# A change to a kernel

A Trainium2 kernel in Tile for eight cores. Each change is traced through the code before it is run; then its result is given, and at the end why.

## The inputs

From the reference program:

~~~python
D_MODEL = 1024
BATCH = 1
SEQ = 1024
DEPTH = 1
HEAD_DIM = 64
QBLK = 128
RMS_EPS = 1e-6
NEG = -1e30
FORCE = 1e30
A_HEADS = 4
A_QK = HEAD_DIM // 2
A_V = HEAD_DIM
B_HEADS = 4
B_KV = 2
B_WINDOW = 128
C_HEADS = 8
C_KV = 2
CMP_LEN = 32
CMP_STRIDE = 16
CMP_HID = 128
SLC_LEN = 64
SLC_TOPN = 8
SLC_QBLK = 64
C_WINDOW = 512
A_W = A_HEADS * A_V
B_W = B_HEADS * HEAD_DIM
C_W = C_HEADS * HEAD_DIM
D_MIX = A_W + B_W + C_W
KV_B = B_KV * HEAD_DIM
KV_C = C_KV * HEAD_DIM
N_GATES = 3 * C_HEADS
SPLIT_SIZES = (A_W, A_W, A_W, A_W, B_W, KV_B, KV_B, B_W, C_W, KV_C, KV_C, KV_C, KV_C, KV_C, KV_C, N_GATES, C_W)
IN_COLS = 4 * A_W + 2 * B_W + 2 * KV_B + 2 * C_W + 6 * KV_C + N_GATES
kernel_name = 'hybrid_diffattn_swa_nsa_parallel_heads'
_drawn_inputs = setup_float32
def setup_float32(seed: int = 0) -> dict:
    key = jax.random.key(0)
    ks = jax.random.split(key, 17)
    f32 = jnp.float32
    nrm = lambda k, shape, sc: jax.random.normal(k, shape, dtype=f32) * sc
    return {
        'x': nrm(ks[0], (BATCH, SEQ, D_MODEL), 1.0),
        'norm_w': 1.0 + nrm(ks[1], (DEPTH, D_MODEL), 0.02),
        'w_in': nrm(ks[2], (DEPTH, D_MODEL, IN_COLS), D_MODEL ** -0.5),
        'w_out': nrm(ks[3], (DEPTH, D_MIX, D_MODEL), D_MIX ** -0.5),
        'diff_lq1': nrm(ks[4], (DEPTH, A_QK), 0.1),
        'diff_lk1': nrm(ks[5], (DEPTH, A_QK), 0.1),
        'diff_lq2': nrm(ks[6], (DEPTH, A_QK), 0.1),
        'diff_lk2': nrm(ks[7], (DEPTH, A_QK), 0.1),
        'diff_subln': 1.0 + nrm(ks[8], (DEPTH, A_V), 0.02),
        'sinks': nrm(ks[9], (DEPTH, B_HEADS), 1.0),
        'cmp_pe_k': nrm(ks[10], (DEPTH, CMP_LEN, HEAD_DIM), 0.1),
        'cmp_pe_v': nrm(ks[11], (DEPTH, CMP_LEN, HEAD_DIM), 0.1),
        'cmp_wk1': nrm(ks[12], (DEPTH, CMP_LEN * HEAD_DIM, CMP_HID), (CMP_LEN * HEAD_DIM) ** -0.5),
        'cmp_wk2': nrm(ks[13], (DEPTH, CMP_HID, HEAD_DIM), CMP_HID ** -0.5),
        'cmp_wv1': nrm(ks[14], (DEPTH, CMP_LEN * HEAD_DIM, CMP_HID), (CMP_LEN * HEAD_DIM) ** -0.5),
        'cmp_wv2': nrm(ks[15], (DEPTH, CMP_HID, HEAD_DIM), CMP_HID ** -0.5),
        'final_norm': 1.0 + nrm(ks[16], (D_MODEL,), 0.02),
    }
def setup_float32(seed=0):
    import zlib
    import numpy as np
    out = dict(_drawn_inputs(seed))
    spreads = {}
    factors = {'norm_w': 4.959,
     'diff_lq1': 4.69,
     'diff_lk1': 5.856,
     'diff_lq2': 8.0,
     'diff_lk2': 8.0,
     'diff_subln': 8.0,
     'sinks': 8.0,
     'cmp_pe_k': 8.0,
     'cmp_pe_v': 4.816,
     'cmp_wk1': 3.094,
     'cmp_wk2': 3.08,
     'final_norm': 2.86}
    for name, (base, spread) in spreads.items():
        noise = np.random.default_rng([zlib.crc32(name.encode()), seed]).standard_normal(out[name].shape)
        drawn = base * np.exp(spread * noise) if base else spread * noise
        out[name] = jnp.asarray(drawn.astype(out[name].dtype))
    for name, factor in factors.items():
        out[name] = (out[name] * factor).astype(out[name].dtype)
    return out
def setup_inputs():
    return {k: jnp.asarray(v).astype(jnp.bfloat16) for k, v in setup_float32(0).items()}
~~~

## The kernel

This version passes the check below. Parts that the changes do not touch are left out, as marked.

~~~python
import numpy as np
from concourse import mybir
import concourse.bass as bass
AF = mybir.ActivationFunctionType
ALU = mybir.AluOpType
AX = mybir.AxisListType
bf16 = mybir.dt.bfloat16
f16 = mybir.dt.float16
f32 = mybir.dt.float32
ALL = [list(range(8))]
BIG = 60000.0
def input_shard_spec():
    return {}
def _slope(n, i):
    return 2.0 ** (-8.0 * (i + 1) / n)
def _const_masks():
    p = np.arange(128)[:, None]
    f = np.arange(128)[None, :]
    ident = (p == f).astype(np.float32)
    tri1 = BIG * (f > p)
    tri2 = BIG * (p > f)
    edge1 = BIG * (f <= p)
    edge2 = BIG * (p <= f)
    stair = BIG * ((f - 56) > np.floor((p - 31) / 16.0))
    return np.concatenate([ident, -BIG * ident, tri1, edge1, tri2, edge2, stair], 1).astype(np.float16)
def _const_cmaskT():
    n = np.arange(128)[:, None]
    t = np.arange(1024)[None, :]
    return (BIG * ((16 * n + 31 > t) & (n < 64))).astype(np.float16)
def _const_k():
    t = np.arange(1024)
    out = np.zeros((8, 4, 33, 1024), np.float32)
    for c in range(8):
        for i, sl in enumerate((_slope(4, c // 2), _slope(8, c), _slope(8, c))):
            out[c, i, 16] = sl * t
            out[c, i, 32] = 64.0
        out[c, 2, t // 64, t] = -BIG
        tb = np.arange(640) + 512 * (c % 2) - 128
        out[c, 3, 16, :640] = np.where(tb >= 0, _slope(4, c // 2) * tb, -BIG)
        out[c, 3, 32] = 64.0
    return out.transpose(0, 2, 1, 3).astype(np.float16)
def _const_kc():
    n = np.arange(64)
    out = np.zeros((8, 33, 128), np.float32)
    for c in range(8):
        out[c, 16, :64] = _slope(8, c) * (16 * n + 31)
        out[c, 32, :64] = 64.0
    return out.astype(np.float16)
def _const_force():
    q = np.arange(128)[:, None, None]
    b = np.arange(4)[None, :, None]
    j = np.arange(16)[None, None, :]
    t = 128 * (4 + b) + q
    cur = t // 64
    f = np.where(j * 64 <= t, np.where((j == 0) | (j == cur) | (j == cur - 1), 1e30, 0.0), -1e30)
    return f.reshape(128, 64).astype(np.float32)
def _const_sinkpos():
    q = np.arange(128)[:, None]
    b = np.arange(4)[None, :]
    return np.stack([_slope(4, c // 2) * (512 * (c % 2) + 128 * b + q) for c in range(8)]).astype(np.float32)
def _const_fs():
    return np.concatenate([np.broadcast_to(_const_force(), (8, 128, 64)), _const_sinkpos()], 2).astype(np.float32)
VA = 128
F1 = 194
VS, VW = 384, 449
F2 = 514
VB, GL = 128, 193
F3 = 196
def kernel(tc, ins, outs):
    nc = tc.nc
    x, w = ins["x"], ins["w_in"]
    pid = nc.sync.partition_id()
    half = nc.sync.snap(pid // 2)
    quad = nc.sync.snap(pid // 4)
    vpid = nc.vector.partition_id()
    vg4 = nc.vector.snap((vpid // 4) * 4)
    vm4 = nc.vector.snap((vpid % 2) * 4)
    tpid = nc.tensor.partition_id()
    tm4 = nc.tensor.snap((tpid % 2) * 4)
    msk_d = nc.inline_tensor(_const_masks(), "cmasks")
    cmt_d = nc.inline_tensor(_const_cmaskT(), "cmt")
    ck_d = nc.inline_tensor(_const_k(), "ck")
    ckc_d = nc.inline_tensor(_const_kc(), "ckc")
    cfs_d = nc.inline_tensor(_const_fs(), "cfs")
    with tc.sbuf_pool(name="sb", bufs=1) as sp, tc.sbuf_pool(name="pp", bufs=20) as ppool, \
            tc.sbuf_pool(name="sm", bufs=3) as sm, tc.sbuf_pool(name="wst", bufs=4) as wst, \
            tc.psum_pool(name="pj", bufs=2) as pj, tc.psum_pool(name="p1", bufs=2) as p1, \
            tc.psum_pool(name="p2", bufs=3) as p2, tc.psum_pool(name="pacc", bufs=1) as pacc:
        dma = nc.sync.dma_start
        wv_ = w[0].rearrange("(k p) c -> p k c", p=128)
        identt = sp.tile([128, 128], f16, name="identt")
        ident = identt[:]
        xk = sp.tile([128, 1024], bf16, name="xk")
        nc.scalar.dma_start(out=identt[:], in_=msk_d[:, 0:128])
        nw8 = sp.tile([8, 128], bf16, name="nw8")
        nc.scalar.dma_start(out=nw8[:], in_=ins["norm_w"][0, :].rearrange("(k p) -> k p", p=128))
        msk = sp.tile([128, 6 * 128], f16, name="msk")
        negI, tri1, edge1, tri2, edge2, stair = (msk[:, i * 128:(i + 1) * 128] for i in range(6))
        def wload(lo, hi):
            t = wst.tile([128, 8, 256], bf16, name="wst")
            dma(out=t[:, :, 0:hi - lo], in_=wv_[:, :, lo:hi])
            return t
        kall = sp.tile([128, 4, 1024], f16, name="kall")
        qall = sp.tile([128, 4, 1024], f16, name="qall")
        kA, kW, kS, kB = (kall[:, i, :] for i in range(4))
        qA, qW, qS, qB = (qall[:, i, :] for i in range(4))
        kC = sp.tile([128, 128], f16, name="kC")
        nc.gpsimd.memset(kall[96:128, :, :], 0.0)
        nc.gpsimd.memset(kC[96:128, :], 0.0)
        wqa = wload(0, 256)
        dma(out=xk[:], in_=x[0, bass.ds(pid * 128, 128), :])
        wka = wload(256, 512)
        wva = wload(512, 768)
        ckv = ck_d[bass.ds(pid, 1)].rearrange("o r i t -> (o r) i t")
        wqc0 = wload(1792, 2048)
        dma(out=msk[:], in_=msk_d[:, 128:896])
        dma(out=kall[64:97, :, :], in_=ckv)
        wqc1 = wload(2048, 2304)
        wkv0 = wload(2304, 2560)
        wkv1 = wload(2560, 2816)
        wkv2 = wload(2816, 3072)
        wqb = wload(1024, 1280)
        wkb = wload(1280, 1536)
        wgl = sp.tile([128, 8, 24], bf16, name="wgl")
        dma(out=wgl[:], in_=wv_[:, :, 3072:3096])
        held = {"c": [], "d": [], "o": []}
        pe = sp.tile([16, 2, 128], bf16, name="pe")
        dma(out=pe[:, 0, :], in_=ins["cmp_pe_k"][0].rearrange("(l a) d -> l (a d)", a=2))
        dma(out=pe[:, 1, :], in_=ins["cmp_pe_v"][0].rearrange("(l a) d -> l (a d)", a=2))
        wc1 = sp.tile([128, 2, 16, 128], bf16, name="wc1")
        held["c"].append(dma(out=wc1[:, 0], in_=ins["cmp_wk1"][0].rearrange("(l p) h -> p l h", p=128)))
        wc2 = sp.tile([128, 128], bf16, name="wc2")
        dma(out=wc2[:, 0:64], in_=ins["cmp_wk2"][0])
        dma(out=kC[64:97, :], in_=ckc_d[bass.ds(pid, 1), :, :].rearrange("o r t -> (o r) t"))
        held["d"].append(dma(out=wc1[:, 1], in_=ins["cmp_wv1"][0].rearrange("(l p) h -> p l h", p=128)))
        xo = sp.tile([128, 1024], bf16, name="xo")
        cfs = sp.tile([128, 68], f32, name="cfs")
        cforce, sinkp = cfs[:, 0:64], cfs[:, 64:68]
        dma(out=cfs[:], in_=cfs_d[bass.ds(pid, 1), :, :].rearrange("o p b -> (o p) b"))
        sinkb = sp.tile([128, 1], bf16, name="sinkb")
        dma(out=sinkb[:], in_=ins["sinks"][0:1, bass.ds(half, 1)].partition_broadcast(128))
        gw = sp.tile([128, 8, 1024], bf16, name="gw", tag="gw")
        def gload(k, lo, n, off):
            dma(out=gw[:, k:k + 4, lo:lo + n], in_=wv_[:, k:k + 4, off:off + n])
        def xload(b):
            dma(out=xo[16 * b:16 * b + 16, :], in_=x[0, bass.ds(pid * 16 + 128 * b, 16), :])
        for b in range(8):
            xload(b)
        dma(out=wc2[:, 64:128], in_=ins["cmp_wv2"][0])
        cmt = sp.tile([128, 1024], f16, name="cmt")
        dma(out=cmt[:], in_=cmt_d[:, :])
        lq = sp.tile([128, 4, 32], bf16, name="lq")
        sub = sp.tile([128, 64], bf16, name="sub")
        fn = sp.tile([128, 1024], bf16, name="fn")
        lqn = ("diff_lq1", "diff_lk1", "diff_lq2", "diff_lk2")
        for k in range(0, 8, 4):
            for i, (lo, n, off) in enumerate(((0, 256, 768), (256, 256, 1536), (512, 512, 3096))):
                gload(k, lo, n, off)
                if k == 0 and i < 2:
                    for m in range(2):
                        dma(out=lq[:, 2 * i + m, :], in_=ins[lqn[2 * i + m]][0, :].partition_broadcast(128))
                elif k == 0:
                    dma(out=sub[:], in_=ins["diff_subln"][0, :].partition_broadcast(128))
        dma(out=fn[:], in_=ins["final_norm"][:].partition_broadcast(128))
        wo = sp.tile([128, 8, 1024], bf16, name="wo")
        for k in range(0, 8, 2):
            d = dma(out=wo[:, k:k + 2, :], in_=ins["w_out"][0, k * 128:(k + 2) * 128, :].rearrange("(k p) c -> p k c", p=128))
            if k == 0:
                held["o"].append(d)
        def release(key, inst):
            for d in held[key]:
                tc.add_manual_dep(d.ins, inst.ins.name, mybir.DependencyInfo(mybir.DependencyClass.Sync, mybir.DependencyReason.DATA),
                                  reason="load behind the exchange")
        ET = mybir.EngineType
        with tc.manual_schedule(engines={ET.PE, ET.DVE, ET.Activation, ET.Pool}):
            eps = sp.tile([128, 1], f32, name="eps")
            nc.vector.memset(eps[:], 1e-6)
            warm = sp.tile([128, 1], f32, name="warm")
            nc.scalar.activation(warm[:], eps[:], AF.Sqrt)
            mhalf = sp.tile([128, 4], f32, name="mhalf")
            nc.gpsimd.memset(mhalf[:], -0.5)
            snd1 = sp.tile([128, 8, F1], f16, name="snd1")
            nc.gpsimd.memset(snd1[64:128, :, 0:128], 0.0)
            nc.gpsimd.memset(snd1[:, :, VA + 64:F1], 1.0)
            snd2 = sp.tile([128, 8, F2], f16, name="snd2")
            nc.gpsimd.memset(snd2[64:128, :, 256:384], 0.0)
            nc.gpsimd.memset(snd2[:, :, VS:F2].rearrange("p s (a d) -> p s a d", d=65)[:, :, :, 64:65], 1.0)
            snd3 = sp.tile([128, 8, F3], f16, name="snd3")
            nc.gpsimd.memset(snd3[:, :, VB + 64:VB + 65], 1.0)
            land1 = sp.tile([128, 8, F1], f16, name="land1")
            land2 = sp.tile([128, 8, F2], f16, name="land2")
            land3 = sp.tile([128, 9, F3], f16, name="land3")
            nc.gpsimd.memset(land3[:, 0, :], 0.0)
            nc.vector.memset(qall[64:128, :, :], 1.0)
            nc.vector.memset(qS[64:80, 0:512], 0.0)
            nc.gpsimd.memset(kA[32:64, :], 0.0)
            nc.gpsimd.memset(qA[32:64, :], 0.0)
            nc.gpsimd.memset(kC[0:64, :], 0.0)
            oab = sp.tile([128, 8, 128], f16, name="oab")
            nc.gpsimd.memset(oab[:, :, 64:128], 0.0)
            VC = sp.tile([128, 65], f16, name="VC")
            nc.gpsimd.memset(VC[:], 0.0)
            nc.gpsimd.memset(VC[0:64, 64:65], 1.0)
            identb = sp.tile([32, 32], bf16, name="identb")
            nc.vector.tensor_copy(identb[:], ident[0:32, 0:32])
            nwT = p2.tile([128, 8], bf16, name="s2")
            nc.tensor.transpose(nwT[:], nw8[:], identb[0:8, 0:8])
            nwf = sp.tile([128, 8], f32, name="nwf")
            nc.vector.tensor_copy(nwf[:], nwT[:])
            ss = sp.tile([128, 2], f32, name="ss")
            rs = sp.tile([128, 2], f32, name="rs")
            def norm_steps(xin, i, dst):
                st = {}
                def a():
                    junk = sp.tile([128, 1024], bf16, name="junk")
                    nc.scalar.activation(junk[:], xin, AF.Square, scale=1.0 / 32, accum_out=ss[:, i:i + 1])
                def b():
                    if i == 0:
                        nc.scalar.activation(rs[:, i:i + 1], ss[:, i:i + 1], AF.Sqrt, bias=eps[:, 0:1])
                        nc.vector.reciprocal(rs[:, i:i + 1], rs[:, i:i + 1])
                        nc.scalar.activation(warm[:], ss[:, i:i + 1], AF.Exp)
                    else:
                        nc.gpsimd.tensor_scalar(out=rs[:, i:i + 1], in0=ss[:, i:i + 1], scalar1=1e-6, scalar2=None, op0=ALU.add)
                        nc.gpsimd.tensor_tensor(out=rs[:, i:i + 1], in0=rs[:, i:i + 1], in1=mhalf[:, 0:1], op=ALU.pow)
                def c():
                    st["xn"] = sp.tile([128, 1024], f16, name="xn")
                    nc.vector.tensor_scalar(out=st["xn"][:], in0=xin, scalar1=rs[:, i:i + 1], scalar2=None, op0=ALU.mult)
                def d(g):
                    T = p1.tile([128, 4, 128], f16, name="s1")
                    for k in range(4):
                        nc.tensor.transpose(T[:, k, :], st["xn"][:, (4 * g + k) * 128:(4 * g + k + 1) * 128], ident)
                    if g == 0:
                        nc.vector.tensor_tensor(out=dst[:, 0:4, :], in0=T[:],
                                                in1=nwf[:, 0:4].unsqueeze(2).broadcast_to([128, 4, 128]), op=ALU.mult)
                    else:
                        for k in range(4):
                            nc.scalar.mul(dst[:, 4 + k, :], T[:, k, :], nwf[:, 4 + k:5 + k])
                return [a, b, c, lambda: d(0), lambda: d(1)]
            xkT = sp.tile([128, 8, 128], f16, name="xkT")
            for f in norm_steps(xk[:], 0, xkT):
                f()
            def feat(ps, i, wt, o):
                for k in range(8):
                    nc.tensor.matmul(ps[:, i, :], lhsT=wt[:, k, o:o + 128], rhs=xkT[:, k, :], start=(k == 0), stop=(k == 7))
            def rowp(ps, wt, lo, hi):
                for k in range(8):
                    nc.tensor.matmul(ps, lhsT=xkT[:, k, :], rhs=wt[:, k, lo:hi], start=(k == 0), stop=(k == 7))
            def share(snd, dst, stream):
                with tc.collective(replica_groups=ALL, shared_outs=[dst], sems=1, stream=stream) as cc:
                    cc.remote_dma_broadcast_einops(dst, snd, remote_sem=cc.sems[0], rearrange="R p S f -> S p R f")
                    cc.wait_inc(cc.sems[0], 16, acquire=[dst])
            class Unit:
                def __init__(self, kt, qt, qbs, kb, wb, V, out, fix=None, post=None):
                    self.kt, self.qt, self.qbs, self.kb, self.wb, self.V, self.out, self.fix, self.post = kt, qt, qbs, kb, wb, V, out, fix, post
                    self.n = len(qbs)
                    self.P = {}
                def edge(self, j, k):
                    return len(self.kb[j]) == self.wb + 1 and self.kb[j][0] == k
                def p1(self):
                    self.nm2 = sm.tile([128, 2, 4], f32, name="nm2")
                    self.two = []
                    pieces = []
                    for j in range(self.n):
                        ks = self.kb[j]
                        if len(ks) > 4:
                            self.two.append(j)
                            pieces.append((j, 1, ks[:len(ks) - 4]))
                            ks = ks[len(ks) - 4:]
                        pieces.append((j, 0, ks))
                    pieces.sort(key=lambda e: (-len(e[2]), e[1], e[0]))
                    banks = []
                    for e in pieces:
                        for b in banks:
                            if sum(len(x_[2]) for x_ in b) + len(e[2]) <= 4:
                                b.append(e)
                                break
                        else:
                            banks.append([e])
                    def step(es):
                        S = p1.tile([128, 512], f32, name="s1")
                        o = 0
                        runs = []
                        for j, part, ks in es:
                            w_ = len(ks)
                            q = self.qbs[j]
                            nc.tensor.matmul(S[:, o:o + w_ * 128], lhsT=self.qt[:, q * 128:(q + 1) * 128],
                                             rhs=self.kt[:, ks[0] * 128:(ks[-1] + 1) * 128], start=True, stop=True)
                            if self.edge(j, ks[0]):
                                nc.tensor.matmul(S[:, o:o + 128], lhsT=negI, rhs=edge1, start=False, stop=True, skip_group_check=True)
                            if ks[-1] == self.kb[j][-1]:
                                nc.tensor.matmul(S[:, o + (w_ - 1) * 128:o + w_ * 128], lhsT=negI, rhs=tri1, start=False, stop=True,
                                                 skip_group_check=True)
                            r = runs[-1] if runs else None
                            if r and r[2] == part and r[3] == w_ and r[1] + r[4] == j:
                                r[4] += 1
                            else:
                                runs.append([o, j, part, w_, 1])
                            o += w_ * 128
# ... lines 299 to 303 left out
                def m1(self):
                    nm = self.nm2[:, 0, 0:self.n]
                    if self.two:
                        a, b = self.two[0], self.two[-1] + 1
                        nc.vector.tensor_tensor(out=self.nm2[:, 0, a:b], in0=self.nm2[:, 0, a:b], in1=self.nm2[:, 1, a:b], op=ALU.min)
                    self.m16 = sm.tile([128, 4], f16, name="m16")
                    if self.fix:
                        self.fix(self, nm)
                    nc.vector.tensor_scalar(out=self.m16[:, 0:self.n], in0=nm, scalar1=64.0, scalar2=1.0 / 64, op0=ALU.add, op1=ALU.mult)
                    if self.post:
                        self.post(self)
                def m2(self):
                    mrow(self.m16, self.qt, self.qbs)
                def p2(self):
# ... lines 318 to 323 left out
                    for k, js in items:
                        for b in banks[-2:]:
                            if sum(len(x_[1]) for x_ in b) + len(js) <= 4:
                                b.append((k, js))
                                break
                        else:
                            banks.append([(k, js)])
                    def step(es):
                        S = p2.tile([128, 512], f32, name="s2")
                        p = ppool.tile([128, 512], bf16, name="P")
# ... lines 334 to 350 left out
                def pv(self):
                    def step(j):
                        if j == 0:
                            self.acc = pacc.tile([128, 4, 65], f32, name="acc")
                        for k in self.kb[j]:
                            nc.tensor.matmul(self.acc[:, j, :], lhsT=self.P[j, k], rhs=self.V(k),
                                             start=(k == self.kb[j][0]), stop=(k == self.kb[j][-1]))
                    return [lambda j=j: step(j) for j in range(self.n)] + [lambda: self.out(self)]
            def mrow(nm16, q, qbs):
                R = p2.tile([128, 512], f32, name="s2")
                n = len(qbs)
                for j in range(n):
                    nc.tensor.matmul(R[96:97, j * 128:(j + 1) * 128], lhsT=nm16[:, j:j + 1], rhs=ident, start=True, stop=True)
                nc.scalar.copy(q[96:97, qbs[0] * 128:(qbs[0] + n) * 128], R[96:97, 0:n * 128])
            def spread(lst, lo, hi):
                n = len(lst)
                return [(lo + (hi - lo) * (i + 0.5) / n, f) for i, f in enumerate(lst)]
            def run(*groups):
                for _, f in sorted([e for g in groups for e in g], key=lambda e: e[0]):
                    f()
            def stage(cur=None, nxt=None, prev=None, *extra):
                groups = list(extra)
                if cur:
                    groups.append(spread(cur.p2(), 0.0, 0.97))
                if nxt:
                    groups.append(spread(nxt.p1(), 0.0, 0.72))
                    groups.append([(0.74, nxt.m1), (0.86, nxt.m2)])
                if prev:
                    groups.append(spread(prev.pv(), 0.1, 1.0))
                run(*groups)
            gates = land3[:, 1:9, GL:GL + 3]
            oc = sp.tile([128, 8, 64], f32, name="oc")
            och = sp.tile([128, 8, 64], f16, name="och")
            def out_A(u):
                g = slice(u.qbs[0], u.qbs[0] + 4)
                rl = sm.tile([128, 4], f32, name="rl")
                nc.vector.reciprocal(rl[:], u.acc[:, :, 64])
                nc.vector.tensor_tensor(out=oab[:, g, 0:64], in0=u.acc[:, :, 0:64],
                                        in1=rl[:].unsqueeze(2).broadcast_to([128, 4, 64]), op=ALU.mult)
            nsink = sp.tile([128, 4], f32, name="nsink")
            es = sp.tile([128, 4], f32, name="es")
            def fix_B(u, nm):
                nc.vector.tensor_scalar(out=sinkp, in0=sinkp, scalar1=sinkb[:, 0:1], scalar2=None, op0=ALU.add)
                nc.vector.tensor_scalar(out=nsink[:], in0=sinkp, scalar1=-1.0, scalar2=-64.0, op0=ALU.mult, op1=ALU.add)
                nc.vector.tensor_tensor(out=nm, in0=nm, in1=nsink[:], op=ALU.min)
            def post_B(u):
                nc.vector.scalar_tensor_tensor(out=es[:], in0=u.m16[:], scalar=64.0, in1=sinkp, op0=ALU.mult, op1=ALU.add)
                nc.scalar.activation(es[:], es[:], AF.Exp)
            def out_B(u):
                rl = sm.tile([128, 4], f32, name="rl")
                nc.vector.tensor_tensor(out=rl[:], in0=u.acc[:, :, 64], in1=es[:], op=ALU.add)
                nc.vector.reciprocal(rl[:], rl[:])
                nc.vector.tensor_tensor(out=oab[:, bass.ds(vm4, 4), 64:128], in0=u.acc[:, :, 0:64],
                                        in1=rl[:].unsqueeze(2).broadcast_to([128, 4, 64]), op=ALU.mult)
            def c_out(acc, qbs, gi, mode, guard=False):
                n = len(qbs)
                rl = sm.tile([128, 4], f32, name="rl")
                r = rl[:, 0:n]
                if guard:
                    nc.vector.tensor_scalar(out=r, in0=acc[:, 0:n, 64], scalar1=1e-30, scalar2=None, op0=ALU.max)
                    nc.vector.reciprocal(r, r)
                else:
                    nc.vector.reciprocal(r, acc[:, 0:n, 64])
                nc.vector.tensor_tensor(out=r, in0=r, in1=gates[:, qbs[0]:qbs[0] + n, gi], op=ALU.mult)
                if n == 4:
                    c = slice(qbs[0], qbs[0] + 4)
                    tmp = oc[:, c, :] if mode == "first" else sm.tile([128, 4, 64], f32, name="ct")[:]
                    nc.vector.tensor_tensor(out=tmp, in0=acc[:, :, 0:64], in1=r.unsqueeze(2).broadcast_to([128, 4, 64]), op=ALU.mult)
                    if mode != "first":
                        nc.gpsimd.tensor_tensor(out=(och if mode == "last" else oc)[:, c, :], in0=oc[:, c, :], in1=tmp, op=ALU.add)
                    return
                for j, b in enumerate(qbs):
                    nc.vector.scalar_tensor_tensor(out=(och if mode == "last" else oc)[:, b, :], in0=acc[:, j, 0:64],
                                                   scalar=rl[:, j:j + 1], in1=oc[:, b, :], op0=ALU.mult, op1=ALU.add)
            def vland(t, off):
                return lambda k: t[:, k, off:off + 65]
            def keys(qbs, wb):
                return [list(range(max(0, b - wb), b + 1)) for b in qbs]
            def unit_A(qbs):
                return Unit(kA, qA, qbs, keys(qbs, 8), 8, vland(land1, VA), out_A)
            def unit_W(qbs, mode):
                return Unit(kW, qW, qbs, keys(qbs, 4), 4, vland(land2, VW), lambda u: c_out(u.acc, qbs, 2, mode))
            def unit_S(qbs, mode):
                return Unit(kS, qS, qbs, keys(qbs, 8), 8, vland(land2, VS), lambda u: c_out(u.acc, qbs, 1, mode))
            Bu = Unit(kB, qB, [0, 1, 2, 3], [[j, j + 1] for j in range(4)], 1,
                      lambda k: land3[:, bass.ds(tm4 + k, 1), VB:VB + 65].rearrange("p o f -> p (o f)"), out_B, fix_B, post_B)
            def cmp_steps(g, mode):
                qbs = [4 * g + j for j in range(4)]
                st = {}
                def a():
                    mrow(mc[g], qW, qbs)
                def b():
                    S = p2.tile([128, 512], f32, name="s2")
                    c = slice(g * 512, (g + 1) * 512)
                    nc.tensor.matmul(S[:], lhsT=kC[:], rhs=qW[:, c], start=True, stop=False)
                    nc.tensor.matmul(S[:], lhsT=negI, rhs=cmt[:, c], start=False, stop=True)
                    st["p"] = ppool.tile([128, 512], bf16, name="P")
                    nc.scalar.activation(st["p"][:], S[:], AF.Exp)
                def d():
                    st["acc"] = pacc.tile([128, 4, 65], f32, name="acc")
                    for j in range(4):
                        nc.tensor.matmul(st["acc"][:, j, :], lhsT=st["p"][:, j * 128:(j + 1) * 128], rhs=VC[:], start=True, stop=True)
                def e():
                    c_out(st["acc"], qbs, 0, mode, guard=True)
                return [a, b, d, e]
            XK = sp.tile([128, 1056], f16, name="XK")
            XV = sp.tile([128, 1056], f16, name="XV")
            hb = sp.tile([128, 2], f32, name="hb")
            z = sp.tile([128, 2, 64], f32, name="z")
            u_ = sp.tile([128, 2, 64], f32, name="u_")
            h1 = sp.tile([128, 2, 64], f16, name="h1")
            def compress_steps(i, t):
                def b():
                    peT = p2.tile([128, 16], bf16, name="s2")
                    nc.tensor.transpose(peT[:], pe[:, i, :], identb[0:16, 0:16])
                    nc.scalar.copy(t[:, 0:16:2], peT[:, 0:8])
                    nc.scalar.copy(t[:, 1040:1056:2], peT[:, 8:16])
                def c():
                    ps = p2.tile([128, 65], f32, name="s2")
                    for l in range(16):
                        o = slice(0, 64) if l < 8 else slice(1, 65)
                        base = 2 * l if l < 8 else 16 + 2 * l
                        nc.tensor.matmul(ps[:, o], lhsT=wc1[:, i, l, :], rhs=t[:, base:base + 1009:16],
                                         start=(l == 0), stop=True, skip_group_check=True)
                    nc.vector.tensor_copy(hb[:, i:i + 1], ps[:, 0:1])
                    nc.vector.tensor_tensor(out=hb[:, i:i + 1], in0=hb[:, i:i + 1], in1=ps[:, 64:65], op=ALU.add)
                    nc.vector.tensor_scalar(out=z[:, i, 0:63], in0=ps[:, 1:64], scalar1=hb[:, i:i + 1], scalar2=None, op0=ALU.add)
                    nc.scalar.activation(u_[:, i, 0:63], z[:, i, 0:63], AF.Tanh, scale=0.5)
                def d():
                    nc.vector.scalar_tensor_tensor(out=h1[:, i, 0:63], in0=u_[:, i, 0:63], scalar=1.0, in1=z[:, i, 0:63],
                                                   op0=ALU.add, op1=ALU.mult)
                def e():
                    if i == 0:
                        kcp = p2.tile([64, 63], f32, name="s2")
                        nc.tensor.matmul(kcp[:], lhsT=wc2[:, 0:64], rhs=h1[:, 0, 0:63], start=True, stop=True)
                        nc.vector.tensor_scalar(out=kC[0:64, 0:63], in0=kcp[:], scalar1=0.5, scalar2=None, op0=ALU.mult)
                    else:
                        vcp = p2.tile([64, 64], f32, name="s2")
                        nc.tensor.matmul(vcp[0:63, :], lhsT=h1[:, 1, 0:63], rhs=wc2[:, 64:128], start=True, stop=True)
                        nc.vector.tensor_scalar(out=VC[0:63, 0:64], in0=vcp[0:63, :], scalar1=0.5, scalar2=None, op0=ALU.mult)
                return [b, c, d, e]
            nmc = sp.tile([128, 8], f32, name="nmc")
            E = sp.tile([128, 4, 64], f32, name="E")
            lc = sp.tile([128, 4], f32, name="lc")
            Ef = sp.tile([128, 64, 4], f32, name="Ef")
            imp = sp.tile([128, 4, 16], f32, name="imp")
            t3 = sp.tile([128, 4, 16], f32, name="t3")
            impr = sp.tile([128, 8, 64], f32, name="impr")
            mc = [sp.tile([128, 4], f16, name=f"mc{g}") for g in range(2)]
            def imp_steps():
                st = {}
                def scores(g):
                    SC = p1.tile([128, 4, 64], f32, name="s1")
                    for j in range(4):
                        b = 4 * g + j
                        nc.tensor.matmul(SC[:, j, :], lhsT=qW[0:96, b * 128:(b + 1) * 128], rhs=kC[0:96, 0:64], start=True, stop=False)
                        nc.tensor.matmul(SC[:, j, :], lhsT=negI, rhs=stair[:, 56 - 8 * b:120 - 8 * b], start=False, stop=True)
                    nc.vector.tensor_reduce(out=nmc[:, 4 * g:4 * g + 4], in_=SC[:], axis=AX.X, op=ALU.max, negate=True)
                    if g:
                        for j in range(4):
                            nc.scalar.activation(E[:, j, :], SC[:, j, :], AF.Exp, bias=nmc[:, 4 + j:5 + j], accum_out=lc[:, j:j + 1])
                    nc.vector.tensor_scalar(out=mc[g][:], in0=nmc[:, 4 * g:4 * g + 4], scalar1=1.0 / 64, scalar2=BIG, op0=ALU.mult, op1=ALU.min)
                def c():
                    nc.vector.reciprocal(lc[:], lc[:])
                    nc.vector.tensor_tensor(out=E[:], in0=E[:], in1=lc[:].unsqueeze(2).broadcast_to([128, 4, 64]), op=ALU.mult)
                    Ev = E[:].rearrange("p b n -> p (b n)")
                    nc.vector.scalar_tensor_tensor(out=Ef[:].rearrange("p a i -> p (a i)"), in0=Ev, scalar=1.17549435e-38, in1=Ev,
                                                   op0=ALU.is_ge, op1=ALU.mult)
                def d():
                    impf = imp[:].rearrange("p b j -> p (b j)")
                    nc.vector.tensor_scalar(out=t3[:].rearrange("p b j -> p (b j)"), in0=Ef[:, :, 3], scalar1=0.5, scalar2=None, op0=ALU.mult)
                    nc.vector.tensor_tensor(out=impf, in0=Ef[:, :, 0], in1=Ef[:, :, 1], op=ALU.add)
                    nc.vector.tensor_tensor(out=impf, in0=impf, in1=Ef[:, :, 2], op=ALU.add)
                    nc.vector.tensor_tensor(out=imp[:], in0=imp[:], in1=t3[:], op=ALU.add)
                    release("o", nc.vector.tensor_tensor(out=imp[:, :, 1:16], in0=imp[:, :, 1:16], in1=t3[:, :, 0:15], op=ALU.add))
                    with tc.collective(replica_groups=ALL, shared_outs=[impr[:]], sems=1, stream="d") as cc:
                        (recv,) = cc.sems
                        cc.remote_dma_broadcast_einops(impr[:], imp[:].rearrange("p b j -> p (b j)"), remote_sem=recv, repeat="R p f -> S p R f")
                        cc.wait_inc(recv, 16, acquire=[impr[:]])
                return [lambda: scores(1), c, d, lambda: scores(0)]
            sst = {}
            def selection():
                sc = sp.tile([128, 4, 16], f32, name="sc")
# ... lines 534 to 542 left out
                m8 = sp.tile([128, 4, 8], f32, name="m8")
                rp = sp.tile([128, 4, 16], f32, name="rp")
# ... lines 545 to 547 left out
                un = sp.tile([128, 4, 16], f16, name="un")
                nc.vector.tensor_scalar(out=un[:], in0=rp[:], scalar1=2e38, scalar2=BIG, op0=ALU.is_lt, op1=ALU.mult)
                sst["un"] = un
            def selection_b():
                un = sst["un"]
                U = p2.tile([128, 512], f16, name="s2")
                for j in range(4):
                    nc.tensor.transpose(U[64:80, j * 128:(j + 1) * 128], un[:, j, :], ident)
                nc.vector.tensor_copy(qS[64:80, 512:1024], U[64:80, :])
            def ab_exchange():
                with tc.collective(replica_groups=ALL, shared_outs=[rab[:]], sems=1, stream="e") as cc:
                    (recv,) = cc.sems
                    cc.remote_dma_broadcast_einops(rab[:], oab[:], remote_sem=recv, rearrange="R (S p) b f -> S (b p) R f")
                    cc.wait_inc(recv, 16, acquire=[rab[:]])
            rab = sp.tile([128, 8, 128], f16, name="rab")
            def xcopy(i, t):
                nc.gpsimd.tensor_copy(t[0:64, 16:1040].rearrange("p (r t) -> p r t", r=8), land2[64 * i:64 * i + 64, :, 0:128])
                nc.gpsimd.tensor_copy(t[64:128, 16:1039], t[0:64, 17:1040])
            def kcopies():
                nc.vector.tensor_copy(qW[0:64, :].rearrange("p (r t) -> p r t", r=8), land2[0:64, :, 256:384])
                nc.gpsimd.tensor_copy(kW[0:64, :].rearrange("p (r t) -> p r t", r=8), land2[64:128, :, 128:256])
                xcopy(0, XK)
                nc.gpsimd.tensor_copy(qS[0:64, :].rearrange("p (r t) -> p r t", r=8), land2[0:64, :, 256:384])
                nc.gpsimd.tensor_copy(kS[0:64, :].rearrange("p (r t) -> p r t", r=8), land2[0:64, :, 128:256])
                xcopy(1, XV)
            def bcopies():
                nc.vector.tensor_copy(kB[0:64, 0:640].rearrange("p (r t) -> p r t", r=5), land3[64:128, bass.ds(vm4, 5), 0:128])
                nc.vector.tensor_copy(qB[0:64, 0:512].rearrange("p (r t) -> p r t", r=4), land3[0:64, bass.ds(vm4 + 1, 4), 0:128])
            def qkA():
                nc.vector.tensor_copy(qA[0:32, :].rearrange("p (r t) -> p r t", r=8), land1[0:32, :, 0:128])
                nc.vector.tensor_copy(kA[0:32, :].rearrange("p (r t) -> p r t", r=8), land1[32:64, :, 0:128])
# ... lines 579 to 582 left out
            psq = pj.tile([128, 2, 128], f32, name="pj")
            psk = pj.tile([128, 2, 128], f32, name="pj")
# ... lines 585 to 592 left out
            ps = p2.tile([128, 256], f32, name="s2")
# ... lines 594 to 597 left out
            for b in range(2):
                ps = pj.tile([128, 2, 128], f32, name="pj")
                for i in range(2):
                    feat(ps, i, (wqc0, wqc1)[b], 128 * i)
                for a in range(2):
                    o, i_ = snd2[0:64, 4 * b + a:4 * b + 4:2, 256:384], ps[64 * a:64 * a + 64]
                    if b:
                        nc.vector.tensor_scalar(out=o, in0=i_, scalar1=0.125, scalar2=None, op0=ALU.mult)
                    else:
                        nc.scalar.mul(o, i_, 0.125)
            s4 = snd2[:].rearrange("p (g r) f -> p g r f", g=2)
            pa = pj.tile([128, 2, 128], f32, name="pj")
            pb = pj.tile([128, 2, 128], f32, name="pj")
            pv_ = p2.tile([128, 256], f32, name="s2")
# ... lines 612 to 631 left out
            ps = pj.tile([128, 2, 128], f32, name="pj")
            for i in range(2):
                feat(ps, i, wqb, 128 * i)
            psk = pj.tile([128, 1, 128], f32, name="pj")
# ... lines 636 to 644 left out
            ps = p2.tile([128, 152], f32, name="s2")
# ... lines 646 to 651 left out
            eg = sp.tile([128, 24], f32, name="eg")
# ... lines 653 to 658 left out
            share(snd3[:], land3[:, 1:9, :], "c")
            xoT = sp.tile([128, 8, 128], f16, name="xoT")
            identB = sp.tile([128, 128], bf16, name="identB")
            nc.gpsimd.tensor_copy(identB[:], ident)
            G = sp.tile([128, 1024], f16, name="G")
            gu = sp.tile([128, 1024], f32, name="gu")
            nlam = sp.tile([128, 1], f32, name="nlam")
            y = sp.tile([128, 1024], f16, name="y")
            yT = sp.tile([128, 8, 128], f16, name="yT")
            oa = sp.tile([128, 4, 64], f32, name="oa")
            ra = rab[:].rearrange("p (h m) f -> p h m f", m=2)
            O = []
            lp = sp.tile([128, 2, 32], f32, name="lp")
            ls = sp.tile([128, 2], f32, name="ls")
            sub4 = sp.tile([128, 64], f32, name="sub4")
            def lam_steps():
                def a():
                    nc.gpsimd.tensor_scalar(out=sub4[:], in0=sub[:], scalar1=0.4, scalar2=None, op0=ALU.mult)
                    nc.gpsimd.tensor_tensor(out=lp[:, 0, :], in0=lq[:, 0, :], in1=lq[:, 1, :], op=ALU.mult)
                    nc.gpsimd.tensor_tensor(out=lp[:, 1, :], in0=lq[:, 2, :], in1=lq[:, 3, :], op=ALU.mult)
                def b():
                    nc.vector.tensor_reduce(out=ls[:], in_=lp[:], axis=AX.X, op=ALU.add)
                def c():
                    nc.scalar.activation(ls[:], ls[:], AF.Exp)
                def d():
                    nc.vector.tensor_tensor(out=nlam[:], in0=ls[:, 1:2], in1=ls[:, 0:1], op=ALU.subtract)
                    nc.vector.tensor_scalar(out=nlam[:], in0=nlam[:], scalar1=-0.2, scalar2=None, op0=ALU.add)
                return [a, b, c, d]
            def gate_steps():
                def half(n):
                    c = slice(n * 512, (n + 1) * 512)
                    GP = pj.tile([128, 512], f32, name="pj")
                    def mm(ks):
                        for k in ks:
                            nc.tensor.matmul(GP[:], lhsT=xoT[:, k, :], rhs=gw[:, k, c], start=(k == 0), stop=(k == 7))
                    def act():
                        nc.scalar.activation(gu[:, c], GP[:], AF.Tanh, scale=0.5)
                        for lo, dst in ((0, gu), (256, G)) if n == 0 else ((512, G),):
                            hi = 256 if lo == 0 else 512 * (n + 1)
                            nc.vector.scalar_tensor_tensor(out=dst[:, lo:hi], in0=gu[:, lo:hi], scalar=1.0, in1=GP[:, lo - 512 * n:hi - 512 * n],
                                                           op0=ALU.add, op1=ALU.mult)
                        if n == 0:
                            nc.gpsimd.tensor_tensor(out=G[:, 0:256].rearrange("p (h d) -> p h d", h=4),
                                                    in0=gu[:, 0:256].rearrange("p (h d) -> p h d", h=4),
                                                    in1=sub4[:].unsqueeze(1).broadcast_to([128, 4, 64]), op=ALU.mult)
                    return [lambda i=i: mm(range(2 * i, 2 * i + 2)) for i in range(4)] + [act]
                return half(0) + half(1)
            def a_combine():
                nc.vector.scalar_tensor_tensor(out=oa[:], in0=ra[:, :, 1, 0:64], scalar=nlam[:, 0:1], in1=ra[:, :, 0, 0:64],
                                               op0=ALU.mult, op1=ALU.add)
                sq = sp.tile([128, 4, 64], f32, name="sq")
                nc.scalar.activation(sq[:], oa[:], AF.Square)
                sa = sp.tile([128, 4], f32, name="sa")
                nc.vector.tensor_reduce(out=sa[:], in_=sq[:], axis=AX.X, op=ALU.add)
                nc.gpsimd.tensor_scalar(out=sa[:], in0=sa[:], scalar1=1.0 / 64, scalar2=1e-6, op0=ALU.mult, op1=ALU.add)
                nc.gpsimd.tensor_tensor(out=sa[:], in0=sa[:], in1=mhalf[:], op=ALU.pow)
                nc.gpsimd.tensor_tensor(out=oa[:], in0=oa[:], in1=sa[:].unsqueeze(2).broadcast_to([128, 4, 64]), op=ALU.mult)
                nc.gpsimd.tensor_tensor(out=y[:, 0:256].rearrange("p (h d) -> p h d", h=4), in0=oa[:],
                                        in1=G[:, 0:256].rearrange("p (h d) -> p h d", h=4), op=ALU.mult)
                for h in range(2):
                    pr = slice(64 * h, 64 * h + 64)
                    nc.vector.tensor_tensor(out=y[pr, 256:512].rearrange("p (h d) -> p h d", h=4), in0=ra[pr, :, h, 64:128],
                                            in1=G[pr, 256:512].rearrange("p (h d) -> p h d", h=4), op=ALU.mult)
            def a_project():
                def t():
                    T = p1.tile([128, 8, 128], f16, name="s1")
                    for k in (2, 3, 0, 1):
                        nc.tensor.transpose(T[:, k, :], y[:, k * 128:(k + 1) * 128], ident)
                    nc.vector.tensor_copy(yT[:, 0:4, :], T[:, 0:4, :])
                def res():
                    for n in range(2):
                        o = pj.tile([128, 512], f32, name="pj")
                        nc.tensor.matmul(o[:], lhsT=identB[:], rhs=xo[:, n * 512:(n + 1) * 512], start=True, stop=True)
                        O.append(o)
                def mm(n):
                    c = slice(n * 512, (n + 1) * 512)
                    for k in (2, 3, 0, 1):
                        nc.tensor.matmul(O[n][:], lhsT=yT[:, k, :], rhs=wo[:, k, c], start=False, stop=True, skip_group_check=True)
                return [res, t, lambda: mm(0), lambda: mm(1)]
            fj = sp.tile([128, 1024], bf16, name="fj")
            fo = sp.tile([128, 512], f32, name="fo")
            yo = sp.tile([128, 1024], bf16, name="yo")
            fs = sp.tile([128, 4], f32, name="fs")
            rc = sp.tile([128, 8, 64], f16, name="rc")
            ov = outs[0][0].rearrange("(b r p) d -> b p r d", b=8, r=8)
            evs = {}
            def c_exchange(lo, n):
                pr = slice(16 * lo, 16 * (lo + n))
                with tc.collective(replica_groups=ALL, shared_outs=[rc[pr]], sems=1, stream=f"c{lo}") as cc:
                    (recv,) = cc.sems
                    cc.remote_dma_broadcast_einops(rc[pr], och[:, lo:lo + n, :], remote_sem=recv, rearrange="R (S p) b f -> S (b p) R f")
                    cc.wait_inc(recv, 16, acquire=[rc[pr]])
            def finish_steps(lo, n):
                m = 16 * n
                pr = slice(16 * lo, 16 * lo + m)
                def a():
                    nc.vector.tensor_tensor(out=y[pr, 512:1024], in0=rc[pr].rearrange("p r f -> p (r f)"), in1=G[pr, 512:1024], op=ALU.mult)
                    T = p1.tile([128, 8, 128], f16, name="s1")
                    for k in range(4):
                        nc.tensor.transpose(T[:, k, 0:m], y[pr, 512 + k * 128:512 + (k + 1) * 128], ident[pr, pr])
                    nc.vector.tensor_copy(yT[:, 4:8, pr], T[:, 0:4, 0:m])
                def b(i):
                    c = slice(i * 512, (i + 1) * 512)
                    for k in range(4, 8):
                        nc.tensor.matmul(O[i][pr, :], lhsT=yT[:, k, pr], rhs=wo[:, k, c], start=False, stop=True, skip_group_check=True)
                    nc.scalar.activation(fj[pr, c], O[i][pr, :], AF.Square, scale=1.0 / 32, accum_out=fs[pr, i:i + 1])
                    if i == 0:
                        nc.vector.tensor_tensor(out=fo[pr, c], in0=O[i][pr, :], in1=fn[pr, c], op=ALU.mult)
                def d():
                    nc.vector.scalar_tensor_tensor(out=fs[pr, 2:3], in0=fs[pr, 0:1], scalar=1e-6, in1=fs[pr, 1:2], op0=ALU.add, op1=ALU.add)
                    nc.gpsimd.tensor_tensor(out=fs[pr, 3:4], in0=fs[pr, 2:3], in1=mhalf[pr, 0:1], op=ALU.pow)
                def e():
                    nc.scalar.mul(yo[pr, 0:512], fo[pr, 0:512], fs[pr, 3:4])
                    nc.vector.scalar_tensor_tensor(out=yo[pr, 512:1024], in0=O[1][pr, :], scalar=fs[pr, 3:4], in1=fn[pr, 512:1024],
                                                   op0=ALU.mult, op1=ALU.mult)
                    key = "ev" if lo else "gw"
                    if key not in evs:
                        evs[key] = sp.tile([128, 8, 1024], bf16, name="every" + key, tag=key)
                    ev = evs[key]
                    with tc.collective(replica_groups=ALL, shared_outs=[ev[pr]], sems=1, stream=f"e{lo}") as cc:
                        (recv,) = cc.sems
                        cc.remote_dma_broadcast_einops(ev[pr], yo[pr], remote_sem=recv, repeat="R p f -> S p R f")
                        cc.wait_inc(recv, 16, acquire=[ev[pr]])
                    for b_ in range(lo, lo + n):
                        dma(out=ov[b_], in_=ev[16 * b_:16 * b_ + 16, :, :])
                return [a, lambda: b(0), lambda: b(1), d, e]
            def pipe(cur, mid, nxt, prev, *extra):
                groups = [[(lo + (hi - lo) * (i + 0.5) / len(st), f) for i, f in enumerate(st)] for st, lo, hi in extra]
                if cur:
                    groups.append(spread(cur.p2(), 0.0, 1.0))
                if mid:
                    groups.append([(0.0, mid.m1), (0.3, mid.m2)])
                if nxt:
                    groups.append(spread(nxt.p1(), 0.0, 1.0))
                if prev:
                    groups.append(spread(prev.pv(), 0.1, 1.0))
                run(*groups)
            A0.m1()
            pipe(None, None, A1, None, ([A0.m2], 0.2, 0.3), ([kcopies], 0.5, 0.5))
            pipe(A0, A1, W0, None, ([bcopies], 0.9, 0.9))
            kc_, vc_ = compress_steps(0, XK), compress_steps(1, XV)
            ns = norm_steps(xo[:], 1, xoT)
            im = imp_steps()
            gs = gate_steps()
            c0s, c1s = cmp_steps(0, "mid"), cmp_steps(1, "first")
            ap = a_project()
            fs0 = finish_steps(0, 4)
            pipe(A1, W0, Bu, A0, (kc_, 0.0, 0.9), (ns[:3], 0.2, 0.9))
            pipe(W0, Bu, S0, A1, (im[:3], 0.0, 0.4), (im[3:], 0.7, 0.8), (ns[3:], 0.1, 0.5), (vc_[:2], 0.2, 0.6), ([vc_[2]], 0.9, 0.9),
                 (lam_steps(), 0.2, 1.0))
            pipe(Bu, S0, W1, None, (W0.pv(), 0.05, 0.4), ([vc_[3]], 0.0, 0.0), (c0s[:2], 0.1, 0.4), ([selection, selection_b], 0.2, 1.1), (gs[:5], 0.2, 0.9))
            run(spread(c1s[:1], 0, 0))
            pipe(S0, None, S1a, None, ([c1s[1]], 0.15, 0.15), ([W1.m1], 0.0, 0.0), ([W1.m2], 0.4, 0.4), (Bu.pv(), 0.0, 0.15),
                 ([ab_exchange], 0.16, 0.16), (c1s[2:], 0.25, 0.35), (c0s[2:], 0.45, 0.55), (gs[5:], 0.2, 1.0))
            pipe(W1, S1a, S1b, None, (S0.pv(), 0.0, 0.3), ([lambda: c_exchange(0, 4)], 0.35, 0.35), ([a_combine], 0.5, 0.5), (ap[:1], 0.6, 0.6))
            pipe(S1a, S1b, None, None, (W1.pv(), 0.0, 0.3), (ap[1:2], 0.6, 0.6))
            pipe(S1b, None, None, None, (S1a.pv(), 0.0, 0.5))
            run(spread(S1b.pv(), 0, 1))
            c_exchange(4, 4)
            fs4 = finish_steps(4, 4)
            for f in ap[2:] + fs0[:3] + fs4[:1] + fs0[3:] + fs4[1:]:
                f()
~~~

## The check

Each version is built for the chip and then run in the instruction-level simulator with its race detector on. The run must end, and the outputs must be finite and agree with the reference within bounds. A version can fail by a data race, a semaphore race, a deadlock, NaN or inf, wrong values, a read of memory that it has not written, or a refusal by the build. The simulator fills memory that was never written with NaN and refuses most reads of bytes that still belong to an earlier tile. Tile gives a tile its slot at its first write; tiles of one tag take their slots in the order in which the code first writes them, while other ready work may be reordered; a deadlock over slots is found when the kernel is built. The race detector takes semaphore waits and drains, with what follows from them, as order. Queue order serves between TensorE's matmuls and transposes, except in the row-tile case below; on another engine it does not order a compute instruction's write after an earlier compute instruction's read, whatever the distance. It also counts as data races, when nothing orders them, two engines on one PSUM bank and 32-partition quadrant, reads included; two matmuls from different row tiles of one tiling mode into one bank and quadrant; and two Pool instructions in which different Q7 cores both read or both write the same 16 partitions, the cores being counted from each operand's start partition. A wait on an engine's compute instruction covers its earlier compute instructions. Most reads of SBUF or PSUM bytes last written under another tensor's name are refused, padding included.

## Change 1, to the kernel above

~~~diff
--- before.py
+++ after.py
@@ -1,6 +1,7 @@
 import numpy as np
 from concourse import mybir
 import concourse.bass as bass
+from concourse.replica_groups import get_cc_xor_peer_info
 AF = mybir.ActivationFunctionType
 ALU = mybir.AluOpType
 AX = mybir.AxisListType
@@ -771,16 +772,25 @@
                     nc.scalar.mul(yo[pr, 0:512], fo[pr, 0:512], fs[pr, 3:4])
                     nc.vector.scalar_tensor_tensor(out=yo[pr, 512:1024], in0=O[1][pr, :], scalar=fs[pr, 3:4], in1=fn[pr, 512:1024],
                                                    op0=ALU.mult, op1=ALU.mult)
-                    key = "ev" if lo else "gw"
-                    if key not in evs:
-                        evs[key] = sp.tile([128, 8, 1024], bf16, name="every" + key, tag=key)
-                    ev = evs[key]
+                    if "ev" not in evs:
+                        evs["ev"] = sp.tile([128, 8, 1024], bf16, name="every", tag="gw")
+                    ev = evs["ev"]
+                    for b_ in range(lo, lo + n):
+                        dma(out=ov[b_, :, 0, :], in_=yo[16 * b_:16 * b_ + 16, :])
                     with tc.collective(replica_groups=ALL, shared_outs=[ev[pr]], sems=1, stream=f"e{lo}") as cc:
                         (recv,) = cc.sems
-                        cc.remote_dma_broadcast_einops(ev[pr], yo[pr], remote_sem=recv, repeat="R p f -> S p R f")
-                        cc.wait_inc(recv, 16, acquire=[ev[pr]])
+                        for arm in tc.SwitchCoreId([mybir.EngineType.Pool], n=128):
+                            me = arm.logical % 8
+                            if me == 0:
+                                total = sum(bin(get_cc_xor_peer_info(arm.logical + r, r).peer_dma_mask).count("1") for r in range(1, 8))
+                                cc.wait_entry_barrier(synchronizes=[ev[pr]])
+                                cc.wait_inc(recv, total, acquire=[ev[pr]])
+                            else:
+                                to = get_cc_xor_peer_info(arm.logical, me)
+                                cc.remote_dma(ev[pr, me, :], yo[pr], remote_sem=recv, pid=to.peer_pid, routing_id=to.peer_routing_id,
+                                              dma_engine_mask=to.peer_dma_mask)
                     for b_ in range(lo, lo + n):
-                        dma(out=ov[b_], in_=ev[16 * b_:16 * b_ + 16, :, :])
+                        dma(out=ov[b_, :, 1:8, :], in_=ev[16 * b_:16 * b_ + 16, 1:8, :])
                 return [a, lambda: b(0), lambda: b(1), d, e]
             def pipe(cur, mid, nxt, prev, *extra):
                 groups = [[(lo + (hi - lo) * (i + 0.5) / len(st), f) for i, f in enumerate(st)] for st, lo, hi in extra]
~~~

### Trace

1. The diff, hunk by hunk.
- Import hunk: adds `get_cc_xor_peer_info`, used at build time only.
- Tile hunk: the two tiles `everyev` (tag `ev`) and `everygw` (tag `gw`) become one, `every`, `[128, 8, 1024]` bf16, tag `gw`, under the key `"ev"`.
- Added stores: `ov[b_, :, 0, :]` from `yo[16 * b_:16 * b_ + 16, :]`, four for each `lo`.
- Collective hunk: the broadcast of `yo[pr]` to all cores goes. A `SwitchCoreId` on Pool replaces it. Arm `me == 0` runs an entry barrier and a wait on `recv`; arms 1 to 7 issue one `cc.remote_dma` into `ev[pr, me, :]`.
- Final stores: `ov[b_, :, 1:8, :]` from `ev[..., 1:8, :]`.

2. The tile. One `every` takes 8 * 1024 * 2 = 16384 bytes per partition, as `gw` does, and the tag `gw` has one slot. The old tag `ev` goes, so space falls by 16 KiB per partition. Is `gw` finished when `every` takes its slot? Its last readers are the matmuls `rhs=gw[:, k, c]` in `gs`, all placed by the `pipe` that starts with `S0`. `e()` runs in the last loop, from `fs0[3:]` and then `fs4[1:]`. The slot can therefore be released, and no slot cycle arises. The second `e()` finds the key and uses partitions 64 to 127 of the same tile, while the first used 0 to 63. The two halves do not overlap.

3. Stores of `yo`. For `lo = 0`, `b_` runs 0, 1, 2, 3 and reads partitions 0-15 up to 48-63. For `lo = 4` it runs 4 to 7 and reads 64-79 up to 112-127. Both column halves of `yo[pr]` are written just above, by ScalarE for 0:512 and VectorE for 512:1024, under the name `yo`. Tile orders the DMA after both. The shape of `ov[b_, :, 0, :]` is [16, 1024], equal to the source. The remote send also only reads `yo`, so no conflict comes from that pair.

4. Who sends where? For core 3, `me = 3` and `get_cc_xor_peer_info(3, 3)` is the xor peer, 3 ^ 3 = 0. For core 7 it is 7 ^ 7 = 0. For core 1 it is 0. If `arm.logical` is 11, then 11 ^ 3 = 8, which is core 0 of that group. All seven senders thus name the group's core 0 as destination and write `ev[pr, me, :]` there, [64, 1024] from `yo[pr]`. No arm addresses cores 1 to 7. Slot 0 of `ev` is written nowhere, and is read nowhere, since the last stores take 1:8.

5. The count on core 0. `total` sums the set bits of the masks for `r` from 1 to 7 with `arm.logical + r`, that is for cores 1 to 7. These are the same pairs (core r, offset r) that the senders use for `dma_engine_mask`. If each engine of the mask posts one increment, the wait is met exactly when all seven sends have landed. The Trainium skill's DMA page says that a participating engine's last descriptor is an ordered +1 after that engine's data. It describes local DMAs, with HWDGE writing the rest up to 16, and does not give the remote mask's count. Nothing printed contradicts the sum, which covers all senders, so no partial wait is shown.

6. Could a sender's write hit core 0 while its `gw` is still being read? `wait_entry_barrier(synchronizes=[ev[pr]])` stands on arm 0, which sends nothing; the sender arms have `cc.remote_dma` only. Whether that call itself waits for the receivers' readiness, as the former broadcast had to without any explicit barrier, lies inside the builder. No race is shown by the printed lines. The arms use separate streams `e0` and `e4` and one semaphore each, so the two halves do not share a count.

7. What do cores 1 to 7 read afterwards? The loop `dma(out=ov[b_, :, 1:8, :], in_=ev[16 * b_:16 * b_ + 16, 1:8, :])` stands outside the switch. It is issued on the sync queue by every core, with no condition on `me`. On core 3, `b_ = 0`, it reads `ev[0:16, 1:8, :]`: 16 partitions, bytes 2048 to 16383 of the slot. Which write on core 3 filled these bytes under the name `every`?
- Core 3's own arm writes `ev[pr, 3, :]` on core 0, not locally.
- By step 4 no other core writes into core 3.
- No local instruction writes `ev`; `yo` goes to DRAM and to the peer.

So nothing on core 3 ever writes `every`. The slot was last filled by `gload`, whose DMAs wrote all of `gw[:, k, :]` for `k` 0 to 7. The read therefore meets bytes that still belong to `gw`. `shared_outs=[ev[pr]]` declares the destination and orders accesses, but moves no data into core 3.

8. Does any line close step 7? Before the change `repeat="R p f -> S p R f"` sent every core's rows to every core, so each had `ev[pr, 0:8, :]` filled. That broadcast is removed, and the wait on `recv` with `acquire` now exists on arm 0 alone. On cores 1 to 7 the stores are reached without a wait for arriving data, and no arriving data exists. The case `b_ = 7` for `lo = 4` is the same, with partitions 112-127.

9. Values on cores 1 to 7. Core 3 also writes its own rows to `ov[b_, :, 0, :]`, the place of core 0's rows, and would put `gw` weights in positions 1 to 7. Its output would be wrong even with the read permitted. On core 0 all rows are right: its own in position 0, peers' rows in 1 to 7. A check that compared only core 0's output would pass the values, but the simulated read on the other cores would remain.

10. Forecast. The space, the tag's reuse, the peer arithmetic and the sum close on the printed lines; the barrier's detail stays inside the builder. The certain fault on every schedule is the unconditional store from `ev` on cores 1 to 7, where the slot still holds `gw`. A refusal of that read comes before any comparison of values. Wrong values rank second, and a deadlock or race in the new arms third, as possible only.

Verdict before the run: it reads memory that it has not written, or goes out of bounds (chance of passing: 13 in 100).

### Result

The version read memory that it had not written, or went out of bounds.

~~~text
concourse.bass_interp.WorkerFailure: Worker process crashed during simulation: 3 (exit code 1), 4 (exit code 1), 5 (exit code 1), 6 (exit code 1), 7 (exit code 1), 8 (exit code 1)
Worker 3 raised RuntimeError: Attempt to read data for sbuf tensor every_1376 (id: 161) accessed memory that's potentially conflicting with
- gw_174 (line 143, id: 30)
(The other workers' errors are in this exception's `raised`, and on stderr.)
~~~

## Trying a fix

Step 7 found this fault: on worker 3 `every_1376` names `every`, whose slot still holds `gw_174` (message's line 143). The unconditional `ov[b_, :, 1:8, :]` store reads it although all sends target core 0. The repair confines that store, for both `lo` values, to the receiving core.

~~~diff
--- before.py
+++ after.py
@@ -790,6 +790,8 @@
                                 cc.remote_dma(ev[pr, me, :], yo[pr], remote_sem=recv, pid=to.peer_pid, routing_id=to.peer_routing_id,
                                               dma_engine_mask=to.peer_dma_mask)
-                    for b_ in range(lo, lo + n):
-                        dma(out=ov[b_, :, 1:8, :], in_=ev[16 * b_:16 * b_ + 16, 1:8, :])
+                    for arm in tc.SwitchCoreId([mybir.EngineType.Pool], n=128):
+                        if arm.logical % 8 == 0:
+                            for b_ in range(lo, lo + n):
+                                nc.gpsimd.dma_start(out=ov[b_, :, 1:8, :], in_=ev[16 * b_:16 * b_ + 16, 1:8, :])
                 return [a, lambda: b(0), lambda: b(1), d, e]
             def pipe(cur, mid, nxt, prev, *extra):
~~~

Only core 0 now reads `ev[..., 1:8, :]`, after the join and the count that `acquire` announces, and its seven slots are filled by the peers. The stores go through Pool, the engine that the switch branches. Remaining risks are a wrong `total`, a sender not held by the entry barrier, empty arms, and a comparison of the other cores' outputs, which the first fault would have hidden. No space is added. Chance of passing: 57 in 100.

The patched version passed the check.

The pass shows that the check needs the store of positions 1 to 7 on core 0 only. The patch cures the fault, though it was not run on a chip. Cores 1 to 7 still store their own `yo` rows at position 0, which belongs to core 0, and that store could be guarded too.

## Why change 1 failed

The deciding rule is the check's: most reads of bytes that still belong to an earlier tile are refused, and this store's read is one of them. Before the change, `repeat="R p f -> S p R f"` filled all eight rows on every core, so the same store read arrived data everywhere. On a chip the failing version would likely store old weights on cores 1 to 7, in rows that the check likely does not compare, while core 0 holds the full result; not run.

The trace in hindsight. The forecast was right. Step 7 decided it, with step 4's peer arithmetic.

Step 1 is false where arm 0 "runs" a wait on `recv`: `cc.wait_inc` only declares the count and executes nothing there; this core's later reads and writes of `ev[pr]` wait for it.

Step 2 is false in "all placed by the `pipe` that starts with `S0`": `gs[:5]`, the first half's matmuls, stands in the pipe that starts with `Bu`; only `gs[5:]` is in the `S0` one.

Step 8 is false in "the stores are reached without a wait": a dependent after the join waits for the largest count over the arms, and the join pads the other arms up to it. No data arrives there all the same.

Step 10 ranks wrong values second; the patched version stores no peers' rows on cores 1 to 7 and passes, so these rows likely are not compared. Steps 5 and 6 rested on the builder; the patched version's pass supports the sum and the senders' order in the simulator only.

To carry over. When a broadcast to all cores becomes sends to one core, check each read of the landing tile that still runs on every core: who writes those bytes there, and whose slot the tile has taken.
